# A change to a kernel

A Trainium2 kernel in Tile. Each change is traced through the code before it is run; then its result is given, and at the end why.

## The inputs

From the reference program:

~~~python
D_MODEL = 1024
BATCH = 1
SEQ = 512
DEPTH = 1
HEAD_DIM = 64
A_HEADS = 6
A_BRANCHES = ((128, 1), (512, 4), (2048, 16))
B_HEADS = 4
B_KEY_DIM = 32
B_VAL_DIM = 64
B_GATE_RANK = 16
B_GATE_TAU = 16.0
B_CHUNK = 16
C_HEADS = 6
C_BLOCK = 256
C_TOPK = 3
C_QCHUNK = 16
REL_BUCKETS = 32
REL_MAX_DIST = 2048
D_FF = 4 * D_MODEL
EPS = 1e-6
NEG_INF = -1e30
A_WIDTH = A_HEADS * HEAD_DIM
B_QK = B_HEADS * B_KEY_DIM
B_WIDTH = B_HEADS * B_VAL_DIM
C_WIDTH = C_HEADS * HEAD_DIM
MIX_WIDTH = A_WIDTH + B_WIDTH + C_WIDTH
IN_SIZES = (A_WIDTH, A_WIDTH, A_WIDTH, B_QK, B_QK, B_WIDTH, B_WIDTH, B_GATE_RANK, C_WIDTH, C_WIDTH, C_WIDTH)
IN_WIDTH = sum(IN_SIZES)
kernel_name = "hybrid_dilated_gla_moba_block"
_drawn_inputs = setup_inputs
def setup_inputs(seed: int = 0) -> dict:
    key = jax.random.key(seed)
    ks = jax.random.split(key, 14)
    f32 = jnp.float32
    nrm = lambda k, shape, s: (jax.random.normal(k, shape, f32) * s)
    return {
        "x": nrm(ks[0], (BATCH, SEQ, D_MODEL), 1.0),
        "norm1_w": 1.0 + nrm(ks[1], (DEPTH, D_MODEL), 0.02),
        "w_in": nrm(ks[2], (DEPTH, D_MODEL, IN_WIDTH), D_MODEL ** -0.5),
        "gla_w_a2": nrm(ks[3], (DEPTH, B_GATE_RANK, B_QK), B_GATE_RANK ** -0.5),
        "gla_b_a": nrm(ks[4], (DEPTH, B_QK), 0.1),
        "gla_norm_w": 1.0 + nrm(ks[5], (DEPTH, B_WIDTH), 0.02),
        "w_out": nrm(ks[6], (DEPTH, MIX_WIDTH, D_MODEL), MIX_WIDTH ** -0.5),
        "norm2_w": 1.0 + nrm(ks[7], (DEPTH, D_MODEL), 0.02),
        "w_ff1": nrm(ks[8], (DEPTH, D_MODEL, D_FF), D_MODEL ** -0.5),
        "w_ff2": nrm(ks[9], (DEPTH, D_FF, D_MODEL), D_FF ** -0.5),
        "rel_bias": nrm(ks[10], (REL_BUCKETS, A_HEADS + C_HEADS), 0.2),
        "final_norm_w": 1.0 + nrm(ks[11], (D_MODEL,), 0.02),
    }
def setup_inputs(seed=0):
    import zlib
    import numpy as np
    out = dict(_drawn_inputs(seed))
    spreads = {}
    factors = {'norm1_w': 3.58,
     'gla_b_a': 4.015,
     'gla_norm_w': 8.0,
     'norm2_w': 10.307,
     'final_norm_w': 8.026,
     'rel_bias': 3.944}
    for name, (base, spread) in spreads.items():
        noise = np.random.default_rng([zlib.crc32(name.encode()), seed]).standard_normal(out[name].shape)
        drawn = base * np.exp(spread * noise) if base else spread * noise
        out[name] = __import__('jax').numpy.asarray(drawn.astype(out[name].dtype))
    for name, factor in factors.items():
        out[name] = (out[name] * factor).astype(out[name].dtype)
    return out
~~~

## The kernel

This version passes the check below. Parts that the changes do not touch are left out, as marked.

~~~python
import math
from contextlib import ExitStack
import numpy as np
import concourse.bass as bass
import concourse.tile as tile
from concourse import mybir
from concourse._compat import with_exitstack
F32 = mybir.dt.float32
F32R = mybir.dt.float32r
I32 = mybir.dt.int32
AF = mybir.ActivationFunctionType
OP = mybir.AluOpType
AX = mybir.AxisListType
S = 512
D = 1024
KT = D // 128
NT = S // 128
NB = S // 128
EPS = 1e-6
BIG = 1e30
LEVELS = (64, 32, 16, 8, 4, 2, 1)
KBS = ((2,), (1, 3), (0,))
KO = (0, 1, 3, 4, 2, 5, 6, 7)
TAU = 1.0 / 16.0
LC, LT, LW, LN, WARM = 1.0, 0.5, 1.0, 0.0, 9
BIGS, SLOTS, WPAIRS, SCRATCH = 43, 22, 5, 2048
NC = 5
ZL, PL = 4.5, 3.2
XP = (0, 1, 2, 3, 4)
NH = 4
def part_name(ap):
    name = ap.tensor.name
    if name[:2] in ("xh", "xl"):
        return f"{name}:{ap.offset // 512 % 2}"
    if name[:2] in ("yh", "yl", "yr"):
        return f"{name}:{ap.offset // 128 % 2}"
    return name
class Op:
    def __init__(self, eng, method, args, kw):
        self.eng, self.method, self.args, self.kw = eng, method, args, kw
        self.out = args[0]
# ... lines 42 to 81 left out
    def __init__(self, name):
        self.name = name
    def __getattr__(self, method):
        return lambda *args, **kw: Op(self.name, method, args, kw)
class Any:
    def __init__(self, *ops, late=None):
        self.ops = ops
        self.late = late or {}
PE, ACT, DVE, POOL, SP = (Engine(n) for n in ("tensor", "scalar", "vector", "gpsimd", "sync"))
class Plan:
    LAT = 0.12
    def __init__(self, nc, resources):
        self.nc = nc
        self.part = dict(scalar=128, vector=128)
        self.clock = dict(tensor=0.0, scalar=0.0, vector=0.0, gpsimd=0.0, sync=0.0, dge=0.0, dma=0.0)
        self.ready = {}
        self.done = {}
        self.free = {k: [0.0] * n for k, n in resources.items()}
        self.streams = []
        self.now = 0.0
    def spawn(self, gen, prio=0):
        self.streams.append(dict(gen=gen, prio=prio, item=None, at=self.now, sent=None, n=len(self.streams)))
    def fire(self, key, t=None):
        self.done[key] = self.now if t is None else t
    def give(self, res):
        self.free[res].append(self.now)
    def start(self, op, at):
        shift = 0.12 * (op.eng in self.part and min(op.part, self.part[op.eng]) < 128)
        return max([self.clock[op.eng] + shift, at] + [self.ready.get(n, 0.0) for n in op.ins])
    def issue(self, op, at):
        getattr(getattr(self.nc, op.eng), op.method)(*op.args, **op.kw)
        t = self.start(op, at)
        if op.eng in self.part:
            self.part[op.eng] = op.part
        self.clock[op.eng] = end = t + op.cost
        if op.method == "dma_start":
            self.clock["dge"] = max(self.clock["dge"], t) + 0.47
            self.clock["dma"] = max(self.clock["dma"], self.clock["dge"] + 0.65) + op.size / 360e3 * (1 + 0.3 * ("turn" in op.outs[0] + op.ins[0]))
            end = self.clock["dma"] + (ZL if op.outs[0][:2] == "zt" else 3.0 if op.outs[0][:2] == "wl" else 0.9 if op.eng != "gpsimd" or "accum_op" in op.kw else PL)
        for n in op.outs:
            self.ready[n] = max(self.ready.get(n, 0.0), end + self.LAT)
        return end
    def best(self, st):
        def end(o):
            return self.start(o, st["at"]) + o.cost + st["item"].late.get(o.eng, 0.0)
        return min(st["item"].ops, key=end) if isinstance(st["item"], Any) else st["item"]
    def run(self):
        while self.streams:
            cand, moved = None, False
            for st in list(self.streams):
                while True:
                    if st["item"] is None:
                        try:
                            moved = True
                            self.now = st["sent"] if st["sent"] is not None else st["at"]
                            st["item"] = st["gen"].send(st["sent"])
                        except StopIteration:
                            self.streams.remove(st)
                            break
                    it = st["item"]
                    if isinstance(it, tuple):
                        kind, key = it
                        if kind == "prio":
                            st["prio"] = key
                        elif kind == "wait":
                            if key not in self.done:
                                break
                            st["at"] = max(st["at"], self.done[key])
                        else:
                            if not self.free[key]:
                                break
                            t = min(self.free[key])
                            self.free[key].remove(t)
                            st["at"] = max(st["at"], t)
                        st["sent"], st["item"] = st["at"], None
                        continue
                    o = self.best(st)
                    first = o[0] if isinstance(o, list) else o
                    t = max(self.start(x, st["at"]) for x in (o if isinstance(o, list) else [o]))
                    if cand is None or (t, st["prio"], st["n"]) < cand[:3]:
                        cand = (t, st["prio"], st["n"], st, o)
                    break
            if cand is None:
                if moved:
                    continue
                if self.streams:
                    raise RuntimeError("streams wait for ever")
                return
            t, _, _, st, o = cand
            end = 0.0
            for x in o if isinstance(o, list) else [o]:
                end = max(end, self.issue(x, t))
            st["item"], st["sent"] = None, end
@with_exitstack
def hybrid_block_kernel(ctx: ExitStack, tc: tile.TileContext, x0_d, xT_d, x_d, w0_d, wv_d, wqk_d, w1_d, w2_d,
                        ba_d, wa2_d, gw_d, nw2_d, fw_d, rb_d, oh_d, cst_d, lm_d, out_d):
    nc = tc.nc
    consts = ctx.enter_context(tc.tile_pool(name="consts", bufs=1))
    wp = ctx.enter_context(tc.tile_pool(name="wp", bufs=BIGS))
    sp = ctx.enter_context(tc.tile_pool(name="sp", bufs=1))
    dr = ctx.enter_context(tc.tile_pool(name="dr", bufs=1, space=bass.MemoryType.DRAM))
    ps = ctx.enter_context(tc.tile_pool(name="ps", bufs=2, space=bass.MemoryType.PSUM))
    ctx.enter_context(tc.manual_schedule())
    BANKS = dict(mm=2, s=2, pt=2, o=1, g=1)
    plan = Plan(nc, dict(BANKS, raw=3, w=WPAIRS, big=BIGS, raw1=9, raw2=8, part=5, lev=4, cnt=1, few=1))
    spawn, fire, give = plan.spawn, plan.fire, plan.give
    late = dict(copy=LC, tt=LT)
    def slot(name, dt=F32, shape=(128, 512)):
        return sp.tile(list(shape), dt, name=name, tag="slot", bufs=SLOTS)
    def big(name, dt=F32, shape=(128, 1024)):
        return wp.tile(list(shape), dt, name=name, tag="big", bufs=BIGS)
    def small(name, shape):
        return sp.tile(list(shape), F32, name=name, tag="small_" + "_".join(map(str, shape)), bufs=16 if shape[1] <= 2 else 8 if shape[1] == 4 else 3)
    def bank(tag, name):
        return ps.tile([128, 512], F32, name=name, tag=tag, bufs=BANKS[tag])
    def f32(ap):
        return ap.bitcast(F32)
    def copy(out, src):
        return Any(ACT.activation(out, src, AF.Copy), DVE.tensor_copy(out, src), late=dict(vector=late["copy"]))
    def tt(out, a, b, op, dve=None):
        return Any(DVE.tensor_tensor(out, a, b, op=op), POOL.tensor_tensor(out, a, b, op=op),
                   late=dict(vector=late["tt"] if dve is None else dve))
    nw = consts.tile([128, 2, KT], F32)
    cst = consts.tile([128, 260], F32)
# ... lines 206 to 209 left out
    rb = consts.tile([128, 128], F32R)
    rbx = consts.tile([128, 12], F32)
    bav = consts.tile([128, 1], F32)
    wa2 = consts.tile([128, 128], F32R)
    wax = consts.tile([128, 128], F32)
    gw = slot("gw", shape=(128, 256))
    ones = consts.tile([128, 128], F32R)
    eps = consts.tile([128, 1], F32)
    rstd = consts.tile([128, NT], F32)
    nrstd = consts.tile([128, NT], F32)
# ... lines 220 to 229 left out
    tab = dr.tile([12, 640], F32, name="tab")
    zr = [[consts.tile([128, 32], F32, name=f"{n}{i}") for n in ("rz", "rzt")] for i in range(2)]
# ... lines 232 to 240 left out
    def piece(key, src, n=1024):
        pieces.append((key, src, n))
    def fetch():
        for key, src, n in pieces[1:]:
# ... lines 245 to 259 left out
    def parts(key, src, n=1024, dram=None):
# ... lines 261 to 280 left out
    def rest(key, lo, dram):
        yield POOL.dma_start(lo, dram, accum_op=OP.add)
        fire(("w", key))
    def give_w():
        give("w")
        give("big")
        give("big")
    def cut():
        for key, src, n in pieces:
# ... lines 290 to 301 left out
    def paired(u):
        first = ((0, (0, 3)), (1, (0, 3)), (0, (5, 1)), (1, (1,)), (0, (2,)), (1, (2,)), (0, (4,)), (1, (4,)), (0, (6,)), (1, (5,)), (1, (6,)))
        return [(u + v, n) for v, ns in (((0, range(7)), (1, range(7))) if u else first) for n in ns]
    B1 = {}
    def fetch1():
        yield ("wait", ("x3", NT - 1, 1))
        quads_ = ((0, 0), (1, 0), (1, 1), (0, 1))
        for u, q in [(0, (0, 0)), (0, (0, 1)), (0, (1, 0)), (1, (0, 0)), (1, (0, 1)), (0, (1, 0, 1)), (1, (1, 0)), (1, (1, 1)), (0, (1, 1))] + [(u, q) for u in range(2, 8) for q in quads_]:
# ... lines 310 to 332 left out
    def added1(t, *sums):
        for q, n in sums:
            if n in (2, 4):
                yield ("wait", ("cut1", 0, {2: 1, 4: 0}[n]))
            yield POOL.dma_start(t, w1_d[0, q[0], q[1]], accum_op=OP.add)
            if n:
                B1[0][n] = t
                fire(("B1", 0, n))
    PLAIN = {0: (0, 0), 3: (0, 1), 6: (1, 1)}
    BYDMA = ((1, 0), (1, 3), (0, 6))
# ... lines 343 to 364 left out
        yield DVE.tensor_tensor(a21, a11, a21, op=OP.add)
        fire(("B1", u, 4))
        yield DVE.tensor_tensor(a11, s1, a11, op=OP.add)
        fire(("B1", u, 2))
        yield ("wait", ("cut1", u, 3))
        yield DVE.tensor_tensor(a12, a12, a11, op=OP.add)
        fire(("B1", u, 5))
    def cut1(u, n):
        yield ("wait", ("B1", u, n))
        yield from parts(("1", u, n), B1[u][n], dram=w1_d[u, PLAIN[n][0], PLAIN[n][1]] if (u, n) in BYDMA else None)
        fire(("cut1", u, n))
        for _ in range((0, 0, 1, 1, 1, 1, 1)[n] if u == 0 else (0, 0, 1, 0, 1, 2, 1)[n]):
            give("big")
        for _ in range((0, 0, 1, 1, 1, 1, 1)[n] if u == 0 else (0, 0, 0, 0, 1, 2, 1)[n]):
            give("raw1")
# ... lines 380 to 402 left out
    def sums2(c, ns):
        def added(ts, q):
            for ip in range(2):
                yield POOL.dma_start(ts[ip], w2_d[c, q[0], q[1], ip], accum_op=OP.add)
        ts = B[c][ns[0]]
# ... lines 408 to 468 left out
    B = {}
    def products(c):
        if not c:
            return ((0, "X", True, ((0, 0, 1),)), (4, "W", True, ((1, 1, 1),)), (6, "W", False, ((1, 0, 1),)), (2, "X", False, ((1, 0, 1),)),
                    (3, "X", False, ((1, 1, 1),)), (1, "Y", True, ((0, 0, 1),)), (5, "X", False, ((0, 1, 1),)))
        m = ((0, "X", True, ((0, 0, 1),)), (4, "W", True, ((1, 1, -1),)), (1, "Y", True, ((0, 0, 1),)), (6, "W", False, ((1, 0, 1),)),
             (2, "X", False, ((1, 0, 1),)), (3, "X", False, ((1, 1, -1),)), (5, "X", False, ((0, 1, -1),)))
        return m if c == NC - 1 else m[:3] + m[4:] + m[3:4]
# ... lines 477 to 516 left out
        yield ACT.activation(xh[k], xT[k], AF.Copy, scale=nw[:, 0, k:k + 1])
# ... lines 518 to 522 left out
        sq = slot("sq")
        yield ("wait", ("ssx", k - 1))
        yield ACT.activation(sq, xT[k], AF.Square)
        yield DVE.tensor_tensor(ssx, ssx, sq, op=OP.add)
        fire(("ssx", k))
    def newton(y, m, t):
        yield DVE.tensor_tensor(t, y, y, op=OP.mult)
        yield DVE.scalar_tensor_tensor(t, t, -0.5, m, op0=OP.mult, op1=OP.mult)
        yield DVE.scalar_tensor_tensor(y, t, 1.5, y, op0=OP.add, op1=OP.mult)
    def rsqrt(y, m, t):
        yield ACT.activation(y, m, AF.Ln)
        yield ACT.activation(y, y, AF.Exp, scale=-0.5)
        yield from newton(y, m, t)
    def load_small():
        yield ("wait", "zeros")
        for t, d in ((cst, cst_d[:, :260]), (masks, cst_d[:, 260:]), (rbx[:32], rb_d[:32]), (rb[64:67, :12], rb_d[32:]), (bav, ba_d), (wax[:16], wa2_d)):
            yield POOL.dma_start(t, d)
        for i in range(2):
            yield POOL.dma_start(oneh[i][:67], oh_d[:, i * 320:(i + 1) * 320])
        fire("consts")
        spawn(bias_table(oneh), 1)
        spawn(stacked(), 1)
        yield POOL.dma_start(lmask, lm_d)
        yield POOL.dma_start(gw, bass.AP(tensor=gw_d.tensor, offset=gw_d.offset, ap=[[0, 128], [1, 256]]))
# ... lines 547 to 568 left out
        yield DVE.tensor_tensor(dl, diag, f32(dh), op=OP.subtract)
# ... lines 570 to 573 left out
        yield [PE.matmul(rps, ones, d, start=(d is dh), stop=(d is dl)) for d in (dh, dl)]
# ... lines 575 to 581 left out
    def stacked():
        yield ACT.activation(rb[:32, :12], rbx[:32], AF.Copy)
        yield DVE.tensor_tensor(rb[32:64, :12], rbx[:32], f32(rb[:32, :12]), op=OP.subtract)
        yield ACT.activation(wa2[:16], wax[:16], AF.Copy)
        yield ACT.activation(wa2[32:48], wax[:16], AF.Copy)
        yield DVE.tensor_tensor(wa2[64:80], wax[:16], f32(wa2[:16]), op=OP.subtract)
        fire("stacked")
    def bias_table(oneh):
        yield ("wait", "b")
        for i in range(2):
            yield ("take", "go"[i])
            vt = bank("go"[i], "vt")
            yield PE.matmul(vt[:, :320], rb, oneh[i], start=True, stop=True)
            vals = slot("vals", shape=(12, 320))
            yield DVE.tensor_copy(vals, vt[:12, :320])
            give("go"[i])
            yield POOL.dma_start(tab[:, i * 320:(i + 1) * 320], vals)
        fire("tab")
# ... lines 600 to 603 left out
    st = {}
    G = []
    hs = [{} for _ in range(NC)]
    def halves(c, f):
        j, ip, i = f // 4, f // 2 % 2, f % 2
        if (j, ip) not in hs[c]:
            yield ("take", "big")
            hs[c][j, ip] = big("h", F32, (128, 2, 2, 256))
        return hs[c][j, ip][:, :, i]
    def split2(ap):
        return ap.rearrange("p (a b) -> p a b", a=2)
    def mix_out(k, src, res, p=None):
# ... lines 616 to 672 left out
        yield PE.matmul(zps, wa2, alT, start=True, stop=True)
        ab = slot("ab")
        la = slot("la")
        yield ACT.activation(ab, zps, AF.Abs, bias=bav)
        yield DVE.tensor_scalar(la, zps, bav, 0.0, op0=OP.add, op1=OP.min)
# ... lines 678 to 680 left out
        yield DVE.tensor_tensor(kB, acc_k, R, op=OP.mult)
# ... lines 682 to 685 left out
        yield ACT.activation(ab, ab, AF.Exp, scale=-1.0)
        yield ACT.activation(ab, ab, AF.Ln, bias=1.0)
        yield DVE.tensor_tensor(la, la, ab, op=OP.subtract)
        b = slot("b")
        yield DVE.tensor_tensor_scan(b, smask, la, 0.0, op0=OP.mult, op1=OP.add)
# ... lines 691 to 816 left out
        yield ACT.activation(ek, ek, AF.Exp, scale=TAU)
        yield DVE.tensor_tensor(ek, kB, ek, op=OP.mult)
# ... lines 819 to 821 left out
        yield ACT.activation(eq, b, AF.Exp, scale=TAU)
        yield DVE.tensor_tensor(eq, qB, eq, op=OP.mult)
        qk = slot("qk")
        yield DVE.tensor_tensor(qk, qB, kB, op=OP.mult)
# ... lines 826 to 840 left out
    def attention(e):
        yield ("wait", "tab")
        yield ("wait", "attn")
        def table(p):
            t = slot("nb")
            return t, SP.dma_start(t, bass.AP(tensor=tab.tensor, offset=tab.offset + (2 * p + e) * 640, ap=[[1, 128], [1, 512]]))
        for p in range(6):
# ... lines 848 to 855 left out
            P = [A1[:, 384:512], A2[:, 0:256], A1[:, 0:384], A0[:, 0:512]]
# ... lines 857 to 941 left out
    def softmax(P, s, nb, key, z):
        mn = small("mn", (128, 1))
        yield DVE.tensor_tensor_reduce(P, s, nb, 1.0, 3e38, OP.add, OP.min, mn)
        give("s")
        yield ACT.activation(P, P, AF.Exp, bias=mn, scale=-1.0, accum_out=z[:, key[2]:key[2] + 1])
        fire(key)
    def row_sums(p, e, z):
# ... lines 949 to 956 left out
        t = dr.tile([8, 128], F32, name=f"zt{p}")
# ... lines 958 to 963 left out
    def moved(p, e, P):
# ... lines 965 to 973 left out
        both = ("turned", p) in plan.done
        fire(("turned", p))
        d = dr.tile([128, 1024], F32, name=f"turn{2 * p + e}")
        yield SP.dma_start(d, t)
        give("big")
        if both:
            d2 = dr.tile([128, 512], F32, name=f"turn{12 + p}")
# ... lines 981 to 986 left out
    def back(dst, d):
        n = d.shape[1]
        for k in range(4):
            yield POOL.dma_start(dst[k * 32:k * 32 + 32].rearrange("p (a c) -> p a c", a=4),
                                 bass.AP(tensor=d.tensor, offset=d.offset + k * (n // 4), ap=[[n, 32], [32 * n, 4], [1, n // 4]]))
    def turned(pt, n, off, kbs, key):
        if kbs == (2,):
            th = slot("th")
        else:
            th = st["th", *key][:, 512 * (kbs == (0,)):]
        yield Any(ACT.activation(th[:, :n], pt[:, :n], AF.Copy), DVE.tensor_copy(th[:, :n], pt[:, :n]),
                  late=dict(vector=late["copy"]))
        give("pt")
        st["th", *key, kbs] = (th, off)
        fire(("th", *key, kbs))
    def dense(acc, w, ah, al, first, last, ks=range(8), cols=slice(0, 512), k0=0):
        wh, wl = w
        ks = list(ks)
        for i, k in enumerate(ks):
            w_ = slice((k0 + i) * 128, (k0 + i + 1) * 128)
            yield [PE.matmul(acc, ww[:, w_], xx[:, cols], start=(first and i + j == 0),
                             stop=(last and i == len(ks) - 1 and j == 2))
                   for j, (ww, xx) in enumerate(((wh, ah[k]), (wh, al[k]), (wl, ah[k])))]
    def v_out(g, t, acc):
        n = 512 if g else 256
        v = vS[g, t] = vT[(g, t - t % 2) if g else (0, 0)][:, t % (2 if g else 4)]
        yield ACT.activation(v, acc[:, :n], AF.Copy, scale=rstd[:, t:t + 1])
        fire(("v", g, t))
        if not g:
            sg, rg = (x[:, t % 2] for x in gates[t // 2])
            yield ACT.activation(rg, acc[:, n:], AF.Copy, scale=nrstd[:, t:t + 1])
        give("mm")
        if g:
            return
        yield ("prio", 2)
        yield [DVE.tensor_scalar(sg, rg, 80.0, None, op0=OP.min), DVE.tensor_tensor(rg, rg, gw, op=OP.mult)]
# ... lines 1023 to 1025 left out
    def v_proj(g):
# ... lines 1027 to 1029 left out
        for c in range(4):
            yield ("wait", ("w", ("v", g, c)))
            hl.append(loaded.pop(("v", g, c)))
        for t in range(NT):
            yield ("take", "mm")
            acc = bank("mm", "vps")
            ts = slice(t * 128, (t + 1) * 128)
            for k in range(KT):
                wh, wl = hl[k // 2]
                w_ = slice((k % 2) * 512, (k % 2) * 512 + 512)
                yield [PE.matmul(acc, xx[:, ts], ww[:, w_], start=(k + j == 0), stop=(k == 7 and j == 2))
                       for j, (xx, ww) in enumerate(((xh[k], wh), (xl[k], wh), (xh[k], wl)))]
                if t == NT - 1 and k % 2:
                    give_w()
# ... lines 1044 to 1067 left out
        st[p] = [q2]
# ... lines 1069 to 1075 left out
        yield DVE.tensor_tensor(tk, acc, R, op=OP.mult)
# ... lines 1077 to 1094 left out
    for _ in range(3):
        plan.free["big"].pop()
    def qk_proj(p):
        for i, out in enumerate((q_out, k_out)):
            yield ("wait", ("w", ("qk", p, i)))
            yield ("take", "mm")
            acc = bank("mm", "qkps")
            yield from dense(acc, loaded.pop(("qk", p, i)), xh, xl, True, True)
            give_w()
            spawn(out(p, acc), 0.5)
    gates = []
    def gate(i):
# ... lines 1107 to 1109 left out
        y, d = (slot(x, shape=(128, 2, 256)) for x in ("y", "d"))
        yield ACT.activation(sg, sg, AF.Exp)
        yield ACT.activation(y, sg, AF.Ln, bias=1.0)
        yield ACT.activation(y, y, AF.Exp, scale=-1.0)
        yield [DVE.scalar_tensor_tensor(d, sg, 1.0, y, op0=OP.add, op1=OP.mult),
               DVE.scalar_tensor_tensor(d, d, -2.0, y, op0=OP.add, op1=OP.mult),
               DVE.tensor_tensor(rg, d, rg, op=OP.mult)]
        G.append(rg.rearrange("p t c -> p (t c)"))
        if i:
            fire("G")
    x3 = {}
    yq = {}
    ssq = {}
    def square_sum(t, half):
        q = small("ssq", (128, 1))
        yield ACT.activation(slot("junk"), x3[t, half], AF.Square, accum_out=q)
        if t in ssq:
            yield DVE.scalar_tensor_tensor(ssq[t], q, 1.0 / D, ssq[t], op0=OP.mult, op1=OP.add)
            fire(("ssq", t))
        else:
            ssq[t] = small("m", (128, 1))
            yield DVE.tensor_scalar(ssq[t], q, 1.0 / D, EPS, op0=OP.mult, op1=OP.add)
    def inv_rms(t):
        yield ("wait", ("ssq", t))
        plan.done.pop(("ssq", t))
        m = ssq.pop(t)
        y, tmp = (small(x, (128, 1)) for x in ("y", "tmp"))
        yield ACT.activation(y, m, AF.Ln)
        yield ACT.activation(y, y, AF.Exp, scale=-0.5)
        yield DVE.scalar_tensor_tensor(tmp, y, m, y, op0=OP.mult, op1=OP.mult)
        yield DVE.scalar_tensor_tensor(y, tmp, -3.0, y, op0=OP.add, op1=OP.mult)
        st["inv", t] = y
    def x2_out(t, half):
        both = t in ssq
        yield from square_sum(t, half)
        if both:
            yield from inv_rms(t)
            y = st.pop(("inv", t))
            yield ("wait", "nw2")
            y0 = [slot("y0") for _ in range(2)]
            yield [DVE.scalar_tensor_tensor(y0[hf], x3[t, hf], y, st["nw2"][:, hf * 512:hf * 512 + 512], op0=OP.mult, op1=OP.mult)
                   for hf in range(2)]
            scaled.append(t)
# ... lines 1153 to 1156 left out
    def load_nw():
        yield ("wait", ("values", 4))
        yield ("take", "big")
        st["nw2"] = t = big("nw2")
        yield SP.dma_start(t, bass.AP(tensor=nw2_d.tensor, offset=nw2_d.offset, ap=[[0, 128], [1, 1024]]))
        yield ACT.activation(t, t, AF.Copy, scale=-0.5)
        fire("nw2")
    scaled = []
    def y_out(t, half, y0):
        r = (("pt", "pt"), ("o", "g"))[t % 2][half]
        yield ("take", r)
        pt = bank(r, "yps")
        yield [PE.transpose(pt[:, i * 128:(i + 1) * 128], y0[:, i * 128:(i + 1) * 128], ident) for i in range(4)]
        src = pt.rearrange("p (k c) -> p k c", k=4)
        yield ("wait", ("yq", half, t // 2))
        *split_, raw = (x[:, :, t % 2 * 128:t % 2 * 128 + 128] for x in yq[half, t // 2])
        if split_:
            hi, lo = split_
            if half == t // 2:
                yield ACT.activation(hi, src, AF.Copy)
                yield DVE.tensor_tensor(lo, src, f32(hi), op=OP.subtract)
            else:
                yield ACT.activation(hi, src, AF.Copy, scale=-1.0)
                yield DVE.scalar_tensor_tensor(lo, src, -1.0, f32(hi), op0=OP.mult, op1=OP.subtract)
            fire(("y", t, half))
        yield ACT.activation(raw, src, AF.Copy)
        give(r)
        fire(("yr", t, half))
    def y_tiles():
        yield ("wait", ("values", 4))
        for j in (1, 0):
            for kh in range(2):
                kinds = (("yh", F32R), ("yl", F32R), ("yr", F32))[2 * (kh == j == 0):]
                for _ in kinds:
                    yield ("take", "big")
                yq[kh, j] = [big(n, d, (128, 4, 256)) for n, d in kinds]
                fire(("yq", kh, j))
    U = {}
    def y_sums():
        def split(n, src):
            yield ("take", "big")
            yield ("take", "big")
            hi, lo = big("Uh", F32R, (128, 4, 256)), big("Ul", F32R, (128, 4, 256))
            yield ACT.activation(hi, src, AF.Copy)
            yield DVE.tensor_tensor(lo, src, f32(hi), op=OP.subtract)
            U[n] = (hi, lo)
            fire(("U", n))
        def whole(n, half, j):
            for t in (2 * j, 2 * j + 1):
                yield ("wait", ("y", t, half))
            U[n] = yq[half, j][:2]
            fire(("U", n))
# ... lines 1209 to 1216 left out
        yield DVE.tensor_tensor(t1, r12, r11, op=OP.subtract)
# ... lines 1218 to 1221 left out
        yield DVE.tensor_tensor(t1, r22, t1, op=OP.subtract)
        yield from split(2, t1)
        yield DVE.tensor_tensor(r22, r12, r22, op=OP.subtract)
# ... lines 1225 to 1227 left out
        yield DVE.tensor_tensor(r21, r21, t1, op=OP.subtract)
# ... lines 1229 to 1232 left out
    def square(h, key):
        yield Any(ACT.activation(h, h, AF.Square), DVE.tensor_tensor(h, h, h, op=OP.mult), late=dict(vector=1.0))
        fire(("hq", *key))
    def a_parts(c):
        def new(name, dt=F32):
            return slot(name, dt, (128, 2, 256))
        def split(n, src, sign=1):
            for ip in range(2):
                yield ("take", "part")
                hi, lo = new("Ah", F32R), new("Al", F32R)
                if sign > 0:
                    yield ACT.activation(hi, src[ip], AF.Copy)
                    yield DVE.tensor_tensor(lo, src[ip], f32(hi), op=OP.subtract)
                else:
                    yield ACT.activation(hi, src[ip], AF.Copy, scale=-1.0)
                    yield DVE.scalar_tensor_tensor(lo, src[ip], -1.0, f32(hi), op0=OP.mult, op1=OP.subtract)
                A[c, n, ip] = (hi, lo)
                fire(("A", c, n, ip))
        def quad(j, half):
            return [hs[c][j, ip][:, half] for ip in range(2)]
        def made(name, a, b, op):
            yield ("take", "big")
            d = big(name, F32, (128, 2, 2, 256))
            d = [d[:, ip] for ip in range(2)]
            for ip in range(2):
                yield DVE.tensor_tensor(d[ip], a[ip], b[ip], op=op)
            return d
        def ready(j, half):
            for ip in range(2):
                if c:
                    yield ("wait", ("hq", c, j, ip, half))
                else:
                    for i in range(2):
                        yield ("wait", ("h", 0, 4 * j + 2 * ip + i))
        def urgent(o):
            if c == NC - 1:
                yield ("prio", 1.4 + o)
        def give_h():
            give("big")
            give("big")
# ... lines 1273 to 1319 left out
    A = {}
    def tag(c, b):
        return (dict(X="mm", Y="s", W="s") if not c else dict(X="s", Y="mm", W="pt") if c < NC - 1 else dict(X="s", Y="pt", W="mm"))[b]
    def add(c, i, q, accs, cols=(slice(0, 512),)):
        n, b_, _, targets = products(c)[i]
        for blk, half, sign in targets:
            t = 2 * blk + q
            if not c:
                yield ("wait", ("x3", t, half))
            if c == NC - 1 and n != 5:
                yield ("prio", 1.3 + i + 2 * (n == 4))
            for acc, cs in zip(accs, cols):
                a, x = acc[:, :cs.stop - cs.start], x3[t, half][:, cs]
                yield DVE.tensor_tensor(x, a, x, op=OP.add) if sign > 0 else DVE.tensor_tensor(x, x, a, op=OP.subtract)
            if c in (0, NC - 1) and not any((blk, half) == g[:2] for p in products(c)[i + 1:] for g in p[3]):
                if not c:
                    spawn(x2_out(t, half), 0)
                else:
                    spawn(square_sum(t, half), 0)
                    spawn(weighted(t, half), 9)
        if not any(p[1] == b_ and not p[2] for p in products(c)[i + 1:]):
            give(tag(c, b_))
        fire(("add", c, b_, q))
    def tail(bk):
        ys = {}
        def total(t, acc, cs=slice(0, 512)):
            yield DVE.tensor_tensor(x3[t, 1][:, cs], x3[t, 1][:, cs], acc, op=OP.subtract)
        def squares(t, cs=slice(0, 512)):
            q = st["q", t] = small("ssq", (128, 1))
            yield ACT.activation(slot("junk")[:, cs], x3[t, 1][:, cs], AF.Square, accum_out=q)
        def mean(t):
            yield DVE.scalar_tensor_tensor(ssq[t], st.pop(("q", t)), 1.0 / D, ssq[t], op0=OP.mult, op1=OP.add)
        def estimate(t):
            ys[t] = y = small("y", (128, 1))
            yield ACT.activation(y, ssq[t], AF.Ln)
            yield ACT.activation(y, y, AF.Exp, scale=-0.5)
        def root(t):
            y, tmp = ys[t], small("tmp", (128, 1))
            yield DVE.scalar_tensor_tensor(tmp, y, ssq[t], y, op0=OP.mult, op1=OP.mult)
            yield DVE.scalar_tensor_tensor(y, tmp, -3.0, y, op0=OP.add, op1=OP.mult)
        def rows(t):
            return slice(t * 128, (t + 1) * 128)
        def second(t, cs=slice(0, 512)):
            n, fs = cs.stop - cs.start, slice(512 + cs.start, 512 + cs.stop)
            of = slot("of")[:, :n]
            yield DVE.scalar_tensor_tensor(of, x3[t, 1][:, cs], ys[t], fw[:, fs], op0=OP.mult, op1=OP.mult)
            yield SP.dma_start(out_d[rows(t), fs], of)
        def first_half(t, eng, dma=SP):
            xw = st.pop(("xw", t))
            yield (ACT.activation(xw, xw, AF.Copy, scale=ys[t]) if eng is ACT else
                   DVE.tensor_scalar(xw, xw, ys[t], None, op0=OP.mult))
            yield dma.dma_start(out_d[rows(t), :512], xw)
        c, one, two = NC - 1, slice(0, 256), slice(256, 512)
        yield ("wait", ("sum", c, 3, 0, 0))
        X = [bk["X", q][0] for q in range(2)]
        yield from total(2, X[0])
        fire(("add", c, "X", 0))
        yield from squares(2)
        yield from mean(2)
        yield from estimate(2)
        yield from root(2)
        yield ("wait", ("sum", c, 3, 1, 0))
        yield from total(3, X[1])
        yield from total(1, X[1][:, two], two)
        fire(("add", c, "X", 1))
        yield from second(2)
        yield ("wait", ("xw", 2))
        yield from first_half(2, ACT)
        yield from squares(3)
        yield from mean(3)
        yield from estimate(3)
        yield ("wait", ("sum", c, 5, 0, 0))
        yield from total(0, X[0])
        yield from squares(0)
        yield from root(3)
        yield from second(3)
        yield from mean(0)
        yield ("wait", ("sum", c, 5, 1, 0))
        yield from total(1, X[1][:, one], one)
        yield from estimate(0)
        yield ("wait", ("xw", 3))
        yield from first_half(3, DVE)
        yield from squares(1, one)
        yield from root(0)
        yield from mean(1)
        yield ("wait", ("xw", 0))
        yield from first_half(0, ACT)
        yield ("wait", ("sum", c, 5, 1, 1))
        yield from total(1, bk["X", 1][1][:, one], two)
        m, sq = small("m", (128, 1)), x3[1, 1][:, two]
        yield DVE.tensor_tensor_reduce(slot("junk")[:, two], sq, sq, 1.0 / D, ssq[1], OP.mult, OP.add, m)
        ssq[1] = m
        yield from estimate(1)
        yield from second(0)
        yield from root(1)
        yield from second(1, one)
        yield ("wait", ("xw", 1))
        yield from first_half(1, ACT, ACT)
        yield from second(1, two)
    def weighted(t, half):
        yield ("wait", "fw")
        yield ("wait", ("w", ("2", NC - 1, 5, 1)))
        if "last w" not in st:
            st["last w"] = small("lw", (128, 1))
            yield POOL.tensor_copy(st["last w"], f32(loaded["2", NC - 1, 5, 1][1][:, :1]))
        st["xw", t] = xw = slot("xw")
        yield POOL.tensor_tensor(xw, x3[t, half], fw[:, half * 512:half * 512 + 512], op=OP.mult)
        fire(("xw", t))
    fw = None
    def load_fw():
        nonlocal fw
        yield ("wait", ("cut2", NC - 1, 1))
        yield ("take", "big")
        fw = big("fw")
        yield SP.dma_start(fw, bass.AP(tensor=fw_d.tensor, offset=fw_d.offset, ap=[[0, 128], [1, 1024]]))
        yield ACT.activation(fw, fw, AF.Copy, scale=-0.5)
        fire("fw")
    def ffn():
        def tag1(u, b_):
            return dict(V="mm", W="o", X="g")[b_] if u > 1 else dict(V=("s", "mm"), W="og", X=("s", "mm"), Z="s")[b_][u]
        def unit_out(u, n, bk, kept):
            c, j = u // 2 + 1, u % 2
            def total(ip, half, acc, part, r):
                if (j, ip) not in hs[c]:
                    yield ("take", "big")
                    hs[c][j, ip] = big("h", F32, (128, 2, 2, 256))
                h = hs[c][j, ip][:, half].rearrange("p a b -> p (a b)")
                if part is None:
                    yield ACT.activation(h, acc, AF.Relu)
                else:
                    yield DVE.tensor_tensor(h, acc, part, op=OP.add if ip or not half else OP.subtract)
                if r:
                    give(r)
                else:
                    fire(("uy", u, n))
                if part is not None:
                    yield ACT.activation(h, h, AF.Relu, scale=1.0 if ip or half else -1.0)
                yield from square(h, (c, j, ip, half))
            if n == 5 and not u:
                return
            if n < 3:
                t = kept[n] = slot("up")
                yield ACT.activation(t, bk["Z" if n == 1 and not u else "VWV"[n]], AF.Copy)
                fire(("uy", u, n))
                if not u and n == 1:
                    give(tag1(u, "Z"))
                if not u and n == 2:
                    yield ("wait", ("uy", u, 1))
                    yield DVE.tensor_tensor(t, t, kept[1], op=OP.add)
                    yield from total(0, 0, bk["W"], t, tag1(u, "W"))
            elif n == 3:
                yield ("wait", ("uy", u, 0))
                yield from total(0, 1, bk["X"], kept[0], tag1(u, "X"))
            elif n == 4:
                yield from total(1, 0, bk["V"], kept[1], None)
            elif n == 5:
                yield from total(0, 0, bk["W"], kept[2], tag1(u, "W"))
            else:
                yield from total(1, 1, bk["V"], None, tag1(u, "V"))
        def units(u):
            bks, kepts = ({u: {}, u + 1: {}} for _ in range(2))
            for u, n in paired(u):
                bk, kept = bks[u], kepts[u]
                b_, new, after = (("V", True, None), ("W", True, None), ("V", False, 0), ("X", True, None),
                                  ("V", False, 2), ("W", False, 1), ("V", False, 4))[n]
                if not u and b_ == "W":
                    b_, new, after = ("W" if n == 5 else "Z"), True, None
                yield ("wait", ("w", ("1", u, n)))
                yield ("wait", ("U", n))
                if new:
                    r = tag1(u, b_)
                    yield ("take", r)
                    bk[b_] = bank(r, "f1" + b_)
                if after is not None:
                    yield ("wait", ("uy", u, after))
                wh, wl = loaded["1", u, n]
                uh, ul = U[n]
                for i in range(2):
                    for k in range(4):
                        w_ = slice(k * 256 + i * 128, k * 256 + i * 128 + 128)
                        yield [PE.matmul(bk[b_][:, i * 256:i * 256 + 256], ww[:, w_], xx[:, k], start=(new and i + k + m == 0),
                                         stop=(k == 3 and m == 2), skip_group_check=True)
                               for m, (ww, xx) in enumerate(((wh, uh), (wh, ul), (wl, uh)))]
                give_w()
                spawn(unit_out(u, n, bk, kept), 1)
        for u in range(0, 8, 2):
            spawn(a_parts(u // 2 + 1), 2)
            yield from units(u)
            if u == 6:
                for _ in range(6):
                    give("part")
            yield from ff2(u // 2 + 1)
    def ff2(c):
            bk = {}
            if c == NC - 1:
                spawn(tail(bk), -3)
            for o, (n, b_, new, _) in enumerate(products(c)):
                for q in range(2):
                    if new:
                        yield ("take", tag(c, b_))
                        bk[b_, q] = [bank(tag(c, b_), "f2" + b_)]
                end = c == NC - 1 and n in (2, 3, 5)
                if end and n == 5:
                    yield ("take", "o")
                    bk[b_, 1].append(bank("o", "f2V"))
                halves = (slice(0, 256), slice(256, 512))
                one = (slice(0, 512),)
                cut_ = {q: halves if len(bk[b_, q]) == 2 else one for q in range(2)}
                steps = [(ip, i, q, (j,)) for q in range(2) for j in range(len(cut_[q])) for ip in range(2) for i in range(2)] if end or not c or n in (2, 3, 5) else [
                    (ip, i, q, range(len(cut_[q]))) for ip in range(2) for i in range(2) for q in range(2)]
                seen = {}
                for ip, i, q, js in steps:
                    yield ("wait", ("A", c, n, ip))
                    yield ("wait", ("w", ("2", c, n, ip)))
                    ah, al = A[c, n, ip]
                    wh, wl = loaded["2", c, n, ip]
                    ts = slice(q * 128, q * 128 + 128)
                    m = seen[q, js[0]] = seen.get((q, js[0]), -1) + 1
                    if not new and m + js[0] == 0:
                        yield ("wait", ("add", c, b_, q))
                        plan.done.pop(("add", c, b_, q))
                    for h_ in js:
                        cs = cut_[q][h_]
                        ws = slice(i * 512 + cs.start, i * 512 + cs.stop)
                        yield [PE.matmul(bk[b_, q][h_][:, :cs.stop - cs.start], aa[:, i, ts], ww[:, ws], start=((new or h_ == 1) and m + j == 0),
                                         stop=(m == 3 and j == 2), skip_group_check=True)
                               for j, (aa, ww) in enumerate(((ah, wh), (al, wh), (ah, wl)))]
                    if i == 1 and q == 1 and js[-1] == len(cut_[q]) - 1:
                        if not c and n == 5:
                            give("big")
                            give("big")
                        else:
                            give_w()
                        give("part")
                    if m == 3 and c == NC - 1 and n in (3, 5):
                        fire(("sum", c, n, q, js[0]))
                    elif m == 3:
                        spawn(add(c, o, q, [bk[b_, q][h_] for h_ in js], [cut_[q][h_] for h_ in js]), -1 if end else 1 if c else 0)
    def main():
        yield from first()
        yield from v_proj(0)
        for p in range(6):
            yield from qk_proj(p)
        yield from v_proj(1)
        yield from ff2(0)
        yield from ffn()
    for k in range(KT):
        piece(("0", k), w0_d[k], 528)
        if k < KT - 1:
            piece(("x", k + 1), xT_d[k])
    for c in range(4):
        piece(("v", 0, c), wv_d[0, c])
# ... lines 1572 to 1578 left out
    for half in range(2):
        for t in range(NT):
            piece(("x3", t, half), x_d[t * 128:(t + 1) * 128, half * 512:half * 512 + 512])
    def first_x():
        for i, cs in enumerate((slice(0, 272), slice(272, 528))):
            yield SP.dma_start(x0n[:, cs], x0_d[:, cs])
            fire(("x", 0, i))
    def norm_weights():
        yield ("wait", ("x", 0, 0))
        yield DVE.tensor_copy(nw.rearrange("p a b -> p (a b)"), x0n[:, 256:272])
        fire("nw")
    def zeros():
        for z in (f32(rb), f32(wa2), f32(oneh[0]), f32(oneh[1]), alr, f32(alT)):
            yield POOL.memset(z, 0.0)
        for i in range(3):
            for e in range(2):
                yield POOL.memset(f32(klz[i][e][64 - 64 * e:128 - 64 * e]), 0.0)
        fire("zeros")
    def start():
        key, src, n = pieces[0]
# ... lines 1599 to 1607 left out
        for t, _ in zr:
            yield POOL.memset(t, 0.0)
        yield ("take", "mm")
        warm = bank("mm", "warm")
        for _ in range(WARM):
            yield PE.matmul(warm[:, :128], f32(ones), f32(ones), start=True, stop=True)
        give("mm")
    spawn(start(), -2)
# ... lines 1616 to 1638 left out
def _bucket(n):
    n = np.maximum(n, 0)
    logv = np.log(np.maximum(n, 1).astype(np.float32) / 16).astype(np.float32) / np.float32(math.log(2048 / 16))
    large = np.minimum(16 + (logv * np.float32(16)).astype(np.int32), 31)
    return np.where(n < 16, n, large)
# ... lines 1644 to 1669 left out
def kernel(x, norm1_w, w_in, gla_w_a2, gla_b_a, gla_norm_w, w_out, norm2_w, w_ff1, w_ff2, rel_bias, final_norm_w):
# ... lines 1671 to 1676 left out
    wi = w_in[0]
    aq, ak, av, bq, bk, bv, br, ba, cq, ck, cv = np.split(
        wi, [384, 768, 1152, 1280, 1408, 1664, 1920, 1936, 2320, 2704], axis=1)
    def kt(w):
        return w.reshape(w.shape[0] // 128, 128, w.shape[1])
    w0 = kt(np.concatenate([bv, ba, bq, bk], axis=1))
    wv = np.stack([kt(np.concatenate(v, axis=1)).reshape(4, 2, 128, 512).transpose(0, 2, 1, 3).reshape(4, 128, 1024)
                   for v in ((av[:, :256], br), (av[:, 256:], cv))])
    def cols(w):
        m = w.shape[1] // 128
        return w.reshape(-1, 128, m, 128).transpose(2, 1, 0, 3)
# ... lines 1688 to 1695 left out
    ins = dict(x0=np.concatenate([xT[0, :, :256], nw.reshape(128, 16), xT[0, :, 256:]], axis=1), xT=xT[1:], x=x[0], w0=w0, wv=wv, wqk=wqk, w1=w1, w2=w2,
               ba=gla_b_a.reshape(128, 1), wa2=gla_w_a2[0], gw=gla_norm_w.reshape(1, 256), nw2=norm2_w.reshape(1, 1024), fw=final_norm_w.reshape(1, 1024),
               rb=np.concatenate([rel_bias, ind]), oh=oh, cst=cst, lm=lm)
    nc = _bacc.Bacc("TRN2", target_bir_lowering=False, num_devices=1, dynamic_dma_scratch_size=SCRATCH)
    arrays, args = {}, []
    for name, arr in ins.items():
        arr = np.ascontiguousarray(arr)
        arrays[f"in_{name}"] = arr
        args.append(nc.dram_tensor(f"in_{name}", arr.shape, mybir.dt.from_np(arr.dtype), kind="ExternalInput").ap())
    args.append(nc.dram_tensor("out_0", (512, 1024), F32, kind="ExternalOutput").ap())
# ... lines 1706 to 1710 left out
~~~

## The check

Each version is built for the chip and then run in the instruction-level simulator with its race detector on. The run must end, and the outputs must be finite and agree with the reference within bounds. A version can fail by a data race, a semaphore race, a deadlock, NaN or inf, wrong values, a read of memory that it has not written, or a refusal by the build. The simulator fills memory that was never written with NaN and refuses most reads of bytes that still belong to an earlier tile. Tile gives a tile its slot at its first write; tiles of one tag take their slots in the order in which the code first writes them, while other ready work may be reordered; a deadlock over slots is found when the kernel is built. The race detector takes semaphore waits and drains, with what follows from them, as order. Queue order serves between TensorE's matmuls and transposes, except in the row-tile case below; on another engine it does not order a compute instruction's write after an earlier compute instruction's read, whatever the distance. It also counts as data races, when nothing orders them, two engines on one PSUM bank and 32-partition quadrant, reads included; two matmuls from different row tiles of one tiling mode into one bank and quadrant; and two Pool instructions in which different Q7 cores both read or both write the same 16 partitions, the cores being counted from each operand's start partition. A wait on an engine's compute instruction covers its earlier compute instructions. Most reads of SBUF or PSUM bytes last written under another tensor's name are refused, padding included.

## Change 1, to the kernel above

~~~diff
--- before.py
+++ after.py
@@ -1351,6 +1351,9 @@
             yield DVE.scalar_tensor_tensor(ssq[t], st.pop(("q", t)), 1.0 / D, ssq[t], op0=OP.mult, op1=OP.add)
         def estimate(t):
             ys[t] = y = small("y", (128, 1))
+            if t == 1:
+                yield DVE.tensor_scalar(y, ssq[t], -0.5, None, op0=OP.pow)
+                return
             yield ACT.activation(y, ssq[t], AF.Ln)
             yield ACT.activation(y, y, AF.Exp, scale=-0.5)
         def root(t):
@@ -1359,15 +1362,19 @@
             yield DVE.scalar_tensor_tensor(y, tmp, -3.0, y, op0=OP.add, op1=OP.mult)
         def rows(t):
             return slice(t * 128, (t + 1) * 128)
-        def second(t, cs=slice(0, 512)):
+        def second(t, cs=slice(0, 512), src=None):
             n, fs = cs.stop - cs.start, slice(512 + cs.start, 512 + cs.stop)
             of = slot("of")[:, :n]
-            yield DVE.scalar_tensor_tensor(of, x3[t, 1][:, cs], ys[t], fw[:, fs], op0=OP.mult, op1=OP.mult)
+            x_, f_ = (x3[t, 1][:, cs], fw[:, fs]) if src is None else (src, st["fwn"])
+            yield DVE.scalar_tensor_tensor(of, x_, ys[t], f_, op0=OP.mult, op1=OP.mult)
             yield SP.dma_start(out_d[rows(t), fs], of)
+        def product(t):
+            st["z", t] = z = slot("xw")
+            yield POOL.tensor_tensor(z, x3[t, 1], fw[:, 512:], op=OP.mult)
         def first_half(t, eng, dma=SP):
             xw = st.pop(("xw", t))
             yield (ACT.activation(xw, xw, AF.Copy, scale=ys[t]) if eng is ACT else
-                   DVE.tensor_scalar(xw, xw, ys[t], None, op0=OP.mult))
+                   eng.tensor_scalar(xw, xw, ys[t], None, op0=OP.mult))
             yield dma.dma_start(out_d[rows(t), :512], xw)
         c, one, two = NC - 1, slice(0, 256), slice(256, 512)
         yield ("wait", ("sum", c, 3, 0, 0))
@@ -1382,6 +1389,10 @@
         yield from total(3, X[1])
         yield from total(1, X[1][:, two], two)
         fire(("add", c, "X", 1))
+        yield ("wait", "f2V")
+        V = bk["X", 1][1][:, one]
+        yield ACT.activation(V, x3[1, 1][:, two], AF.Copy, scale=-1.0)
+        fire("seeded")
         yield from second(2)
         yield ("wait", ("xw", 2))
         yield from first_half(2, ACT)
@@ -1398,24 +1409,26 @@
         yield from total(1, X[1][:, one], one)
         yield from estimate(0)
         yield ("wait", ("xw", 3))
+        yield from squares(1, one)
+        yield from product(0)
+        yield from root(0)
         yield from first_half(3, DVE)
-        yield from squares(1, one)
-        yield from root(0)
         yield from mean(1)
         yield ("wait", ("xw", 0))
         yield from first_half(0, ACT)
+        z = st.pop(("z", 0))
+        yield ACT.activation(z, z, AF.Copy, scale=ys[0])
+        yield SP.dma_start(out_d[rows(0), 512:], z)
         yield ("wait", ("sum", c, 5, 1, 1))
-        yield from total(1, bk["X", 1][1][:, one], two)
-        m, sq = small("m", (128, 1)), x3[1, 1][:, two]
-        yield DVE.tensor_tensor_reduce(slot("junk")[:, two], sq, sq, 1.0 / D, ssq[1], OP.mult, OP.add, m)
+        m = small("m", (128, 1))
+        yield DVE.tensor_tensor_reduce(slot("junk")[:, two], V, V, 1.0 / D, ssq[1], OP.mult, OP.add, m)
         ssq[1] = m
         yield from estimate(1)
-        yield from second(0)
         yield from root(1)
-        yield from second(1, one)
+        yield from second(1, two, V)
         yield ("wait", ("xw", 1))
         yield from first_half(1, ACT, ACT)
-        yield from second(1, two)
+        yield from second(1, one)
     def weighted(t, half):
         yield ("wait", "fw")
         yield ("wait", ("w", ("2", NC - 1, 5, 1)))
@@ -1433,6 +1446,8 @@
         fw = big("fw")
         yield SP.dma_start(fw, bass.AP(tensor=fw_d.tensor, offset=fw_d.offset, ap=[[0, 128], [1, 1024]]))
         yield ACT.activation(fw, fw, AF.Copy, scale=-0.5)
+        st["fwn"] = slot("fwn")[:, :256]
+        yield ACT.activation(st["fwn"], fw[:, 768:], AF.Copy, scale=-1.0)
         fire("fw")
     def ffn():
         def tag1(u, b_):
@@ -1522,6 +1537,7 @@
                 if end and n == 5:
                     yield ("take", "o")
                     bk[b_, 1].append(bank("o", "f2V"))
+                    fire("f2V")
                 halves = (slice(0, 256), slice(256, 512))
                 one = (slice(0, 512),)
                 cut_ = {q: halves if len(bk[b_, q]) == 2 else one for q in range(2)}
@@ -1538,10 +1554,12 @@
                     if not new and m + js[0] == 0:
                         yield ("wait", ("add", c, b_, q))
                         plan.done.pop(("add", c, b_, q))
+                    if js[0] == 1 and m == 0:
+                        yield ("wait", "seeded")
                     for h_ in js:
                         cs = cut_[q][h_]
                         ws = slice(i * 512 + cs.start, i * 512 + cs.stop)
-                        yield [PE.matmul(bk[b_, q][h_][:, :cs.stop - cs.start], aa[:, i, ts], ww[:, ws], start=((new or h_ == 1) and m + j == 0),
+                        yield [PE.matmul(bk[b_, q][h_][:, :cs.stop - cs.start], aa[:, i, ts], ww[:, ws], start=(new and m + j == 0),
                                          stop=(m == 3 and j == 2), skip_group_check=True)
                                for j, (aa, ww) in enumerate(((ah, wh), (al, wh), (ah, wl)))]
                     if i == 1 and q == 1 and js[-1] == len(cut_[q]) - 1:
~~~

### Trace

1. Hunks in order.
 - `estimate`: for t == 1, a DVE `pow` replaces ACT Ln and Exp.
 - `second` gains `src`, which then pairs with `st["fwn"]`.
 - `product(t)`: a new "slot" tile `z`, written by Pool from `x3[t, 1]` and `fw[:, 512:]`.
 - `first_half`: `eng.tensor_scalar` replaces `DVE.tensor_scalar`.
 - `tail`: waits "f2V", ACT writes `-x3[1, 1][:, two]` into columns 0:256 of the second X bank (tag "o"), fires "seeded".
 - `tail` end: reordered; block 0's second half goes through `z`; the last sum of squares reads `V, V`; `second(1, two, V)`.
 - `load_fw`: new "slot" tile `fwn`, 256 columns used.
 - `ff2`: fires "f2V", waits "seeded", drops `h_ == 1` from `start`.

2. `estimate(1)`. `DVE.tensor_scalar(y, ssq[t], -0.5, None, op0=OP.pow)` gives m^-0.5 on [128,1] in SBUF. `root(1)` then computes tmp = y·m·y and y = (tmp − 3)·y, which is −2/√m at the fixed point. Ln and Exp gave the same quantity. The mean square plus EPS is positive, so no NaN arises. Closed by the unchanged `root`.

3. The signs of the seed. Before, `total(1, ..., two)` made x = x − P. Now V starts at −x and matmuls add P, so V = −(x − P). `fwn` is `-fw[:, 768:]`, and `second(1, two, ...)` formerly used fs = 768:1024, so the columns agree. fw holds −0.5w, so fwn is 0.5w; V·ys·fwn = (−x)(−2r)(0.5w) = x·r·w. The sign closes.

4. Does a matmul without `start` add onto the ACT seed? The Trainium skill, on PSUM, says that ScalarE writes leave the written-bits alone and that a matmul without the flag adds only where the bit is set. The last earlier user of "o" must be found: `tag1(u, "W")` is "o" for u > 1, and `paired(6)` runs u = 6 with n 0 to 6, then u = 7. For u = 7, n = 1 is new: i = 0, k = 0, m = 0 has start and writes columns 0:256 on 128 partitions; i = 1 writes columns 256:512 without start. n = 5 adds to both. So all 512 columns have set bits on all four quadrants. "o" has one bank, so f2V gets that same bank. Then in `ff2(4)` the n = 5 group with js = (1,) adds onto columns 0:256, where the seed lies. Closed by `start=(new and i + k + m == 0)` with M = 128.

5. Other matmuls under the changed `start`. For n = 5 `new` is False; js = (0,) had no start before either. For new products `len(cut_[q]) == 1`, so h_ is 0 and `new and m + j == 0` is unchanged. Only the seeded group changes.

6. Can the two new events wait on each other? `tail` reaches `("wait", "f2V")` after firing ("add", 4, "X", 1). `ff2` reaches n = 5 after issuing n = 3 and firing ("sum", 4, 3, 1, 0), then takes "o", given by unit 7's n = 5 `total`, and fires "f2V" before any wait on an add or on "seeded". Its q = 0 group needs ("add", 4, "X", 0), fired earlier; q = 1, j = 0 needs ("add", 4, "X", 1), fired before the f2V wait; q = 1, j = 1, m = 0 needs "seeded", which needs only f2V. No cycle among these events.

7. Bank order. The seed on ACT precedes the matmuls that add to it through Tile's dependency on the bank, and DVE reads V after ("sum", 4, 5, 1, 1), again with dependencies recorded. `x3[1, 1][:, two]` is final for the seed, because `total(1, X[1][:, two], two)` is yielded just before. Later nothing writes that half of x3.

8. `product(0)` on Pool: both inputs and output are in SBUF, dtype F32, and `total(0, X[0])` came earlier. `z` is first written by Pool and then scaled by `ys[0]` after `root(0)`. Is `fw` ready? `("wait", ("xw", 2))` precedes it, and `weighted` waits for "fw". `fwn` is written before `fire("fw")`. Both closed.

9. Slots. `fwn` occupies one of 22 slots to the end. Parts may number 5 + 6 = 11, two slots each, so 22 slots at full use, and an extra long-lived tile could tighten the rotation. Whether 11 unconsumed parts coincide with a live `fwn` depends on `a_parts` and `cut2`, partly left out. `fwn` comes after ("cut2", 4, 1), when the first products may already have freed parts. This stays a possible deadlock, not an established one.

10. Legality of the new operands. `second(1, two, V)`: in0 is V in PSUM, ys is a [128,1] pointer in SBUF, `fwn` is in SBUF, output in SBUF. One PSUM tensor input, legal. The seed is an fp32 ACT write to PSUM, legal.

11. The remaining one: `DVE.tensor_tensor_reduce(slot("junk")[:, two], V, V, 1.0 / D, ssq[1], OP.mult, OP.add, m)`. The old form had `sq, sq` from x3, both SBUF. Now in0 and in1 are the same PSUM slice. The Trainium skill, on PSUM, states that a VectorE instruction may take at most one tensor input from PSUM, and that with two the second reads as zeros with no chip error. Is either exception met? Neither input is a pointer scalar, and the instruction is no match-value pair. So the operand pair breaks a hardware rule. The kernel elsewhere respects it: `unit_out` copies a bank into `kept` before combining it with another bank.

12. Consequence where nothing refuses it: the product V·0 sums to 0, so m stays at `ssq[1]`, which lacks 256 of 1024 columns. The mean square of rows 128 to 255 would be about three quarters of the true value and their outputs about 15 percent too large. That would be wrong values, finite.

13. Weighing. The two-PSUM-input instruction is emitted on every schedule and is met first when the kernel is built. An operand that the hardware rules forbid is expected to be stopped there; if the builder lets it through, wrong values follow from step 12. The printed lines do not show which of the two, so some doubt remains. The slot pressure of step 9 is only possible. The forecast is a refusal by the build over `V, V`, with wrong values as the second candidate.

Verdict before the run: the build refuses it (chance of passing: 14 in 100).

### Result

The version was refused by the build.

~~~text
AssertionError: custom_op TENSOR_TENSOR_REDUCE: in0 and in1 are both PSUM; copy one to SBUF first
  line 1725, in kernel: hybrid_block_kernel(tc, *args)
  line 1656, in hybrid_block_kernel: plan.run()
  line 173, in run: end = max(end, self.issue(x, t))
  line 112, in issue: getattr(getattr(self.nc, op.eng), op.method)(*op.args, **op.kw)
~~~

## Trying a fix

Step 11 found this fault: in0 and in1 named by the message are the two V operands of DVE.tensor_tensor_reduce in tail, both the same slice of PSUM bank f2V. The repair must form the sum of squares with one PSUM input; ACT Square with accum_out does, followed by mean(1).

~~~diff
--- before.py
+++ after.py
@@ -1421,7 +1421,7 @@
         yield SP.dma_start(out_d[rows(0), 512:], z)
         yield ("wait", ("sum", c, 5, 1, 1))
-        m = small("m", (128, 1))
-        yield DVE.tensor_tensor_reduce(slot("junk")[:, two], V, V, 1.0 / D, ssq[1], OP.mult, OP.add, m)
-        ssq[1] = m
+        q = st["q", 1] = small("ssq", (128, 1))
+        yield ACT.activation(slot("junk")[:, two], V, AF.Square, accum_out=q)
+        yield from mean(1)
         yield from estimate(1)
         yield from root(1)
~~~

Square reads V once and is blind to its sign; mean(1) adds q/D to ssq[1], the same quantity as before, and second(1, two, V) has one PSUM tensor input. One small tile replaces another, though ssq[1] lives slightly longer. The larger risks were hidden by the refusal: fwn beside up to 11 parts in 22 slots, the seed under start=False, and pow. They leave the outcome only moderately likely to pass. Chance of passing: 62 in 100.

The patched version was refused by the build.

~~~text
DOES NOT COMPILE: (TensorScalarPtr: I-6158)Source Kernel "kernel:"File "kernel.py",line 112 [INTERNAL_ERROR] [NCC_IXCG864] ISA check failed
 6# 0x000055D404BE359B in bin/walrus_driver
[cut]
~~~

### A second try, on top of the first

The refusal over two PSUM inputs is gone, and a second one that it hid now shows. NCC_IXCG864 is raised in code generation for TensorScalarPtr I-6158; line 112 is only issue, common to all instructions, and the text is cut. Change 1 adds two DVE scalar forms: second(1, two, V), and estimate(1) with op0=OP.pow. The first pairs a PSUM tensor, a pointer and an SBUF tensor; zps with bav and src with hi already use such operands separately. OP.pow on DVE occurs nowhere else in the printed lines, so it is the likely cause, though the message names neither operation nor operand. A repair must supply m^-0.5 before root(1) by an accepted form. The Ln and Exp pair in estimate does so for other rows; only the pow branch needs removal.

~~~diff
--- before.py
+++ after.py
@@ -1352,7 +1352,4 @@
         def estimate(t):
             ys[t] = y = small("y", (128, 1))
-            if t == 1:
-                yield DVE.tensor_scalar(y, ssq[t], -0.5, None, op0=OP.pow)
-                return
             yield ACT.activation(y, ssq[t], AF.Ln)
             yield ACT.activation(y, y, AF.Exp, scale=-0.5)
~~~

estimate(1) becomes the Ln and Exp pair already accepted for rows 0, 2 and 3, and root(1) still refines its result to -2/sqrt(m). No tile is added. The seed, product(0), fwn and the reordered tail stay. If the refused instruction was instead second(1, two, V), the same message returns; behind it the accumulation onto the ACT seed still has to run for the first time. The pow reading is the stronger one. Chance of passing: 70 in 100.

The patched version passed the check.

The runs confirm both causes: the `V, V` refusal went with the first patch, and the `TensorScalarPtr` refusal went when the `pow` branch alone was removed. Which property of that form the check rejects is not shown. The slot doubt in the first forecast rested on left-out lines. The patch, not run on a chip, cures both faults; it gives up `pow` for block 1 and keeps the seed, "f2V", "seeded", `product` and `fwn`.

## Why change 1 failed

Two rules decide the case. The first is in the message and on the Trainium skill's PSUM page: a VectorE instruction may take at most one tensor input from PSUM. Before the change the square read `sq, sq`, with `sq = x3[1, 1][:, two]` in SBUF; keeping the last half block in PSUM moved both inputs at once.

The second fault stood behind it. An instruction must also pass the ISA check of code generation, and the form `DVE.tensor_scalar(y, ssq[t], -0.5, None, op0=OP.pow)` did not: with that branch gone and nothing else altered, the build went through. Before the change `estimate` took `AF.Ln` and `AF.Exp` on ACT for block 1 too, so no such form was emitted there.

The square on ACT has one PSUM input, and `mean(1)` adds q/D to `ssq[1]`, so the sum is the same quantity: a cure, not a silencing.

On a chip. The build refuses this version, so no program exists and nothing reaches a chip.

The trace in hindsight. Step 11 decided the first refusal, and the result settles step 13's doubt whether the builder stops the pair. The second refusal was foreseen nowhere in the trace, though the first try listed `pow` among its risks: step 2 closed `pow` on its arithmetic, which holds, and step 10 weighed the legality of the new operands without taking up the operation.

Recounted: V·ys·fwn is x·r·w, since −2r times 0.5w meets −x; 5 + 6 = 11 parts at two slots make 22; 256 of 1024 columns missing leaves about three quarters, and 1/√0.75 is about 1.155.

Step 9 rested on left-out lines (`a_parts`, `cut2`). The patched version keeps `fwn` and passes, which answers its slot doubt. Steps 4, 6 and 7 are likewise borne out, as the seed, "f2V" and "seeded" remain there. Step 12 was not run.

To carry over. When a change leaves a result in PSUM that used to be brought to SBUF, count the PSUM tensor inputs of each Vector instruction that now reads it, the same slice given twice included. For an operation that the kernel has not used before on an engine, right arithmetic is not enough: whether the engine's instruction accepts it is a separate question.
